# A change to a kernel

A Trainium2 kernel in raw Bass. Each change is traced through the code before it is run; then its result is given, and at the end why.

## The inputs

From the reference program:

~~~python
D_MODEL = 1024
BATCH = 1
SEQ = 256
DEPTH = 2
DEC_BATCH = 1
DEC_SEQ = 1024
PAST_LEN = 256
GRID_W = 64
HEAD_DIM = 64
A_HEADS = 8
A_KV_HEADS = 2
A_GROUP = A_HEADS // A_KV_HEADS
A_WIDTH = A_HEADS * HEAD_DIM
B_HEADS = 4
B_QK_DIM = 32
B_V_DIM = 64
B_WIDTH = B_HEADS * B_V_DIM
C_HEADS = 4
C_DK = 32
C_DV = 64
C_WIDTH = C_HEADS * C_DV
GATE_RANK = 16
GLA_TAU = 16.0
CHUNK = 64
D_MIX = A_WIDTH + B_WIDTH + C_WIDTH
Q_BLOCK = 128
ROPE_THETA = 10000.0
EPS = 1e-6
IN_SIZES = (A_WIDTH, A_KV_HEADS * HEAD_DIM, A_KV_HEADS * HEAD_DIM,
            B_HEADS * 2 * B_QK_DIM, B_HEADS * 2 * B_QK_DIM, B_WIDTH,
            C_HEADS * C_DK, C_HEADS * C_DK, C_WIDTH, 2 * GATE_RANK, D_MIX)
IN_WIDTH = sum(IN_SIZES)
kernel_name = 'hybrid_diffusion_parallel_heads_step'
~~~

The reference program's inputs, by name, type and shape:

~~~text
x_prompt: float32 [1, 256, 1024]
x_sample: float32 [1, 1024, 1024]
c: float32 [1, 1024]
cache_a_k: float32 [1, 2, 2, 256, 64]
cache_a_v: float32 [1, 2, 2, 256, 64]
cache_b_k: float32 [1, 2, 4, 256, 64]
cache_b_v: float32 [1, 2, 4, 256, 64]
state_c_fwd: float32 [1, 2, 4, 32, 64]
state_c_bwd: float32 [1, 2, 4, 32, 64]
c_ctx: float32 [1024]
w_mod: float32 [2, 1024, 3072]
b_mod: float32 [2, 3072]
g_pre: float32 [2, 1024]
g_post: float32 [2, 1024]
w_in: float32 [2, 1024, 3104]
w_out: float32 [2, 1024, 1024]
a_q_gain: float32 [2, 64]
a_k_gain: float32 [2, 64]
b_lambda_q1: float32 [2, 32]
b_lambda_k1: float32 [2, 32]
b_lambda_q2: float32 [2, 32]
b_lambda_k2: float32 [2, 32]
b_out_gain: float32 [2, 64]
c_gate_w_fwd: float32 [2, 16, 128]
c_gate_b_fwd: float32 [2, 128]
c_gate_w_bwd: float32 [2, 16, 128]
c_gate_b_bwd: float32 [2, 128]
c_out_gain: float32 [2, 64]
~~~

## The kernel

This version passes the check below. Parts that the changes do not touch are left out, as marked.

~~~python
from contextlib import ExitStack
import concourse.bass as bass
from concourse import mybir
F32 = mybir.dt.float32
F32R = mybir.dt.float32r
ACT = mybir.ActivationFunctionType
ALU = mybir.AluOpType
AX_X = mybir.AxisListType.X
P = 128
D_MODEL = 1024
DEPTH = 2
SEQ, DEC_SEQ, PAST = 256, 1024, 256
GRID_W = 64
HEAD_DIM = 64
A_HEADS, A_KV = 8, 2
B_HEADS, B_QK, B_V = 4, 32, 64
C_HEADS, C_DK, C_DV = 4, 32, 64
RANK, TAU = 16, 16.0
EPS = 1e-6
ROPE_THETA = 10000.0
KD = D_MODEL // P
TS = DEC_SEQ // P
TP = SEQ // P
T = TS + TP
TOK = T * P
NB = 512
Z_COLS = 3 * NB
C_COL0 = Z_COLS
LR_COL0 = C_COL0 + NB
U_COL0 = LR_COL0 + 2 * RANK
IN_WIDTH = U_COL0 + D_MODEL
BLOCKS = [("z", 2 * NB, NB), ("z", 0, NB), ("z", NB, NB), ("c", C_COL0, NB), ("lr", LR_COL0, P),
          ("u", U_COL0, NB), ("u", U_COL0 + NB, NB)]
Z_BLOCKS = 3
RING = 12
STAGES = 3
def tile_rows(t):
    return slice(t * P, (t + 1) * P)
class Chain:
    def __init__(self, eng, sem):
        self.eng, self.sem, self.n = eng, sem, 0
    def __call__(self, ins):
        self.n += 1
        ins.then_inc(self.sem, 1)
        self.eng.wait_ge(self.sem, self.n)
class ProjectionFront:
    def __init__(self, nc, ctx, l, io, per, s):
        self.l, self.io, self.per, self.s = l, io, per, s
        self.stage = ctx.enter_context(nc.sbuf_tensor("w_stage", [P, STAGES, NB], F32))
        self.xs = ctx.enter_context(nc.sbuf_tensor("x_tiles", [P, 2, D_MODEL], F32))
        self.xn = ctx.enter_context(nc.sbuf_tensor("x_normed", [P, D_MODEL], F32))
        self.ss = ctx.enter_context(nc.sbuf_tensor("x_stats", [P, 3, T], F32))
        self.tp = [ctx.enter_context(nc.psum_tensor(f"h_tr{i}", [P, KD, P], F32)) for i in range(2)]
    def load_x(self, sp, t):
        s, io = self.s, self.io
        if t >= 2:
            sp.wait_ge(s["p_xn"], t - 1)
        new, old, r = ((io["y_sample"], io["x_sample"], t * P) if t < TS
                       else (io["y_prompt"], io["x_prompt"], (t - TS) * P))
        with sp.If(self.l < 1):
            sp.dma_start(self.xs[:, t % 2, :], old[r:r + P, :]).then_inc(s[f"p_x{t % 2}"], 16)
        with sp.Else():
            sp.dma_start(self.xs[:, t % 2, :], new[r:r + P, :]).then_inc(s[f"p_x{t % 2}"], 16)
    def load_w(self, sp, first, end):
        s = self.s
        for n in range(first, min(end, KD * len(BLOCKS))):
            (_, c0, cols), k = BLOCKS[n // KD], n % KD
            if n >= STAGES:
                sp.wait_ge(s["p_wlo"], n - STAGES + 1)
            sp.dma_start(self.stage[:, n % STAGES, 0:cols],
                         self.io["w_in"][bass.ds(self.l, 1), k * P:(k + 1) * P, c0:c0 + cols].rearrange("a p n -> (a p) n")
                         ).then_inc(s[f"p_w{n % STAGES}"], 16)
    def square(self, act, t):
        s, ss = self.s, self.ss
        act.wait_ge(s[f"p_x{t % 2}"], 16 * (t // 2 + 1))
        if t:
            act.wait_ge(s["p_turned"], t)
        act.activation(self.xn[:, :], self.xs[:, t % 2, :], ACT.Square, accum_out=ss[:, 0, t:t + 1]).then_inc(s["p_sq"], 1)
        act.wait_ge(s["p_sq"], t + 1)
        act.activation(ss[:, 1, t:t + 1], ss[:, 0, t:t + 1], ACT.Sqrt, bias=self.per["eps"][:, :],
                       scale=1.0 / D_MODEL).then_inc(s["p_std"], 1)
    def norm_x(self, dve, t):
        s, ss = self.s, self.ss
        dve.wait_ge(s["p_std"], t + 1)
        dve.reciprocal(ss[:, 2, t:t + 1], ss[:, 1, t:t + 1]).then_inc(s["p_rstd"], 1)
        dve.wait_ge(s["p_rstd"], t + 1)
        dve.tensor_scalar(self.xn[:, :], self.xs[:, t % 2, :], ss[:, 2, t:t + 1], None, ALU.mult).then_inc(s["p_xn"], 1)
    def turn(self, pe, t):
        s = self.s
        pe.wait_ge(s["p_xn"], t + 1)
        if t >= 2:
            pe.wait_ge(s["p_h32"], t - 1)
        for k in range(KD):
            mm = pe.transpose(self.tp[t % 2][:, k, :], self.xn[:, k * P:(k + 1) * P], self.per["ident"][:, :])
        mm.then_inc(s["p_turned"], 1)
def modulation_block(nc, l, io, per, f, s):
    NT = 3 * KD
    WST, KH = 4, KD // 2
    CH = 3 * D_MODEL // NB
    MB = NB // P
    with ExitStack() as ctx:
        def sb(name, shape, dt=F32):
            return ctx.enter_context(nc.sbuf_tensor(name, shape, dt))
# ... lines 104 to 116 left out
        acc = [ctx.enter_context(nc.psum_tensor(f"mod_acc{i}", [P, NB], F32)) for i in range(2)]
        tr = ctx.enter_context(nc.psum_tensor("mod_tr", [P, NB], F32))
        col = ctx.enter_context(nc.psum_tensor("mod_col", [P, NT, 4], F32))
        block = ctx.enter_context(nc.Block())
        def layer(ap):
            return ap[bass.ds(l, 1)]
        @block.sync
        def _(sp):
            def load_w(i):
                c, k0 = i // 2, (i % 2) * KH
                if i >= WST:
                    sp.wait_ge(s["m_lo"], i - WST + 1)
                src = io["w_mod"][bass.ds(l, 1), k0 * P:(k0 + KH) * P, c * NB:(c + 1) * NB]
                sp.dma_start(wst[:, i % WST, :, :], src.rearrange("a (k p) n -> p (a k) n", p=P)).then_inc(s[f"m_w{i % WST}"], 16)
            for i in range(WST):
                load_w(i)
            sp.dma_start(rows[0:NT, :], layer(io["b_mod"]).rearrange("a (m p) -> (a m) p", p=P)).then_inc(s["m_small"], 16)
            sp.dma_start(rows[NT:NT + KD, :], layer(io["g_pre"]).rearrange("a (m p) -> (a m) p", p=P)).then_inc(s["m_small"], 16)
# ... lines 135 to 140 left out
            C = C_HEADS * C_DK
# ... lines 142 to 146 left out
            for i in range(WST, 2 * CH):
                load_w(i)
            f.load_x(sp, 0)
            f.load_x(sp, 1)
            f.load_w(sp, 0, STAGES)
        @block.tensor
        def _(pe):
            def turn(c):
                pe.wait_ge(s["m_evac"], c + 1)
                for m in range(MB):
                    mm = pe.transpose(col[:, c * MB + m, :], parts[:, c, m * P:(m + 1) * P], per["ident"][0:4, 0:4])
                mm.then_inc(s["m_turned"], 1)
            pe.wait_ge(s["m_cond"], 2)
            for i in range(2 * CH):
                c = i // 2
                pe.wait_ge(s["m_lo"], i + 1)
                if i % 2 == 0 and c >= 2:
                    pe.wait_ge(s["m_evac"], c - 1)
                for kk in range(KH):
                    for q, w in enumerate((w_hi, w_lo)):
                        mm = pe.matmul(acc[c % 2][:, :], cond[:, (i % 2) * KH + kk, :], w[:, i % 2, kk, :],
                                       start=(i % 2 == 0 and kk == 0 and q == 0), stop=(i % 2 == 1 and kk == KH - 1 and q == 1))
                mm.then_inc(s["m_used"], 1)
                if i % 2 and c:
                    turn(c - 1)
            f.turn(pe, 0)
# ... lines 173 to 176 left out
        def _(act):
            def hi(i):
                act.wait_ge(s[f"m_w{i % WST}"], 16 * (i // WST + 1))
                if i >= 2:
                    act.wait_ge(s["m_used"], i - 1)
                act.copy(w_hi[:, i % 2, :, :], wst[:, i % WST, :, :]).then_inc(s["m_hi"], 1)
            hi(0)
            hi(1)
            for c in range(CH):
# ... lines 186 to 189 left out
                act.wait_ge(s["m_used"], 2 * c + 2)
                act.copy(parts[:, c, :], acc[c % 2][0:4, :]).then_inc(s["m_evac"], 1)
                if c + 1 < CH:
                    hi(2 * c + 3)
# ... lines 194 to 225 left out
def projection_block(nc, l, io, per, f, s):
    with ExitStack() as ctx:
        def sb(name, shape, dt=F32):
            return ctx.enter_context(nc.sbuf_tensor(name, shape, dt))
# ... lines 230 to 234 left out
        h32 = sb("h32", [P, KD, P])
        zt = sb("z_raw", [P, 3, NB])
        zo = sb("z_out", [P, 3, NB])
        tm = sb("z_tmp", [P, 3, NB])
        hst = sb("head_stats", [P, 2, 3, A_HEADS])
        zp = [ctx.enter_context(nc.psum_tensor(f"z_acc{i}", [P, NB], F32)) for i in range(4)]
        block = ctx.enter_context(nc.Block())
        Zs, Us = io["Zs"], io["Us"]
        NW = KD * len(BLOCKS)
        def group(t):
            return 0 if t < TS else 1
        uses = []
        for b, (kind, _, _) in enumerate(BLOCKS):
            if kind in ("z", "u"):
                uses += [(b, kind, t) for t in range(T)]
            elif kind == "c":
                uses += [(b, f"cT{m}", tb) for m in range(2) for tb in range(3)] + [(b, "cv", t) for t in range(T)]
            else:
                uses += [(b, "lr", tb) for tb in range(3)]
        first_use = {b: min(i for i, u in enumerate(uses) if u[0] == b) for b in range(len(BLOCKS))}
        last_use = {b: max(i for i, u in enumerate(uses) if u[0] == b) for b in range(len(BLOCKS))}
        U_USE0 = first_use[len(BLOCKS) - 2]
        def new_stores(slot, i):
            return sum(2 for j in range(slot, i, 3) if j % T >= TS and BLOCKS[j // T][1] > 0)
        def tok_block(tb):
            return slice(tb * NB, min((tb + 1) * NB, TOK))
        def free_ring(eng, n):
            b, k = divmod(n - RING, KD)
            if k < KD - 1:
                eng.wait_ge(s["p_wfree"], b * (KD - 1) + k + 1)
            else:
                eng.wait_ge(s["p_acc"], last_use[b] + 1)
        @block.sync
        def _(sp):
            def store_z(b, t):
                i = b * T + t
                sp.wait_ge(s["p_zo"], i + 1)
                c0 = BLOCKS[b][1]
                sp.dma_start(Zs[tile_rows(t), c0:c0 + NB], zo[:, i % 3, :]).then_inc(s[f"p_out{i % 3}"], 16)
                if t >= TS:
                    rows = slice((t - TS) * P, (t - TS + 1) * P)
                    outs = {0: (), NB: (("new_a_k", 0, A_KV), ("new_a_v", A_KV * HEAD_DIM, A_KV)),
                            2 * NB: (("new_b_k", 0, B_HEADS), ("new_b_v", B_HEADS * B_V, B_HEADS))}[c0]
                    for name, c, heads in outs:
                        dst = io[name][bass.ds(l, 1), :, rows, :].rearrange("a h t d -> t (a h) d")
                        sp.dma_start(dst, zo[:, i % 3, c:c + heads * HEAD_DIM].rearrange("t (h d) -> t h d", h=heads)
                                     ).then_inc(s[f"p_new{i % 3}"], 16)
            def store_u(b, t):
                j = (b - len(BLOCKS) + 2) * T + t
                i = Z_BLOCKS * T + j
                sp.wait_ge(s["p_ev"], U_USE0 + j + 1)
                c0 = BLOCKS[b][1] - U_COL0
                sp.dma_start(Us[tile_rows(t), c0:c0 + NB], zo[:, i % 3, :]).then_inc(s[f"p_out{i % 3}"], 16)
            ahead = 4 + STAGES
            f.load_x(sp, 2)
            f.load_w(sp, STAGES, KD)
            f.load_x(sp, 3)
            for b, (kind, _, _) in enumerate(BLOCKS):
                f.load_w(sp, (b + 1) * KD, (b + 1) * KD + ahead)
                for t in range(T):
                    if b == 0 and t + 4 < T:
                        f.load_x(sp, t + 4)
                    if t == T - 2:
                        f.load_w(sp, (b + 1) * KD + ahead, (b + 2) * KD)
                    if kind == "z":
                        store_z(b, t)
                    elif kind == "u":
                        store_u(b, t)
            n = Z_BLOCKS * T + 2 * T
            for i in range(3):
                sp.wait_ge(s[f"p_out{i}"], 16 * len(range(i, n, 3)))
                sp.wait_ge(s[f"p_new{i}"], 16 * new_stores(i, Z_BLOCKS * T))
        @block.tensor
        def _(pe):
            def product(i, acc, lhs, rhs, b, w_first):
                if i >= 4:
                    pe.wait_ge(s["p_ev"], i - 3)
                last = i == last_use[b]
                for k in range(KD):
                    n = b * KD + k
                    slot = n % RING
                    if i == first_use[b]:
                        pe.wait_ge(s["p_wlo"], n + 1)
                    parts = ((h_hi, w_hi), (h_hi, w_lo), (h_lo, w_hi))
                    for q, (hh, ww) in enumerate(parts):
                        w_ap, h_ap = ww[:, slot, rhs if not w_first else lhs], hh[:, k, lhs if not w_first else rhs]
                        mm = pe.matmul(acc, w_ap if w_first else h_ap, h_ap if w_first else w_ap,
                                       start=(k == 0 and q == 0), stop=(k == KD - 1 and q == 2))
                        if last and q == 2 and k < KD - 1:
                            mm.then_inc(s["p_wfree"], 1)
                if last:
# ... lines 326 to 329 left out
            for i, (b, what, j) in enumerate(uses):
                acc = zp[i % 4]
                if b == 0:
                    pe.wait_ge(s["p_h"], j + 1)
                if what in ("z", "u"):
                    product(i, acc[:, :], tile_rows(j), slice(0, NB), b, False)
                elif what == "cv":
                    product(i, acc[:, 0:2 * P], tile_rows(j), slice(2 * P, 4 * P), b, False)
                else:
                    m = 0 if what == "lr" else int(what[2])
                    tb = tok_block(j)
                    product(i, acc[:, 0:tb.stop - tb.start], slice(m * P, (m + 1) * P), tb, b, True)
                if b == 0 and j + 2 < T:
                    f.turn(pe, j + 2)
        @block.scalar
        def _(act):
            def hi_h(t):
                act.wait_ge(s["p_h32"], t + 1)
                act.copy(h_hi[:, :, tile_rows(t)], h32[:, :, :]).then_inc(s["p_hhi"], 1)
            def hi_w(n):
                cols = BLOCKS[n // KD][2]
                act.wait_ge(s[f"p_w{n % STAGES}"], 16 * (n // STAGES + 1))
                if n >= RING:
                    free_ring(act, n)
                act.copy(w_hi[:, n % RING, 0:cols], stage[:, n % STAGES, 0:cols]).then_inc(s["p_whi"], 1)
            def evacuate(i):
                b, what, j = uses[i]
                act.wait_ge(s["p_acc"], i + 1)
                acc = zp[i % 4]
                if what == "z":
                    if i >= 3:
                        act.wait_ge(s["p_zo"], i - 2)
                    act.copy(zt[:, i % 3, :], acc[:, :]).then_inc(s["p_ev"], 1)
                elif what == "u":
                    q = Z_BLOCKS * T + i - U_USE0
                    act.wait_ge(s[f"p_out{q % 3}"], 16 * len(range(q % 3, q, 3)))
                    act.activation(zo[:, q % 3, :], acc[:, :], ACT.Silu).then_inc(s["p_ev"], 1)
                elif what == "cv":
                    act.copy(per["cv"][:, j, :], acc[:, 0:2 * P]).then_inc(s["p_ev"], 1)
                else:
                    tb = tok_block(j)
                    rows = 2 * RANK if what == "lr" else P
                    dst = per["lrT"] if what == "lr" else per["cqT"] if what == "cT0" else per["ckT"]
                    act.copy(dst[0:rows, tb], acc[0:rows, 0:tb.stop - tb.start]).then_inc(s["p_ev"], 1)
            def head_std(i):
                if BLOCKS[i // T][1] > NB:
                    return
                heads = A_HEADS if BLOCKS[i // T][1] == 0 else A_KV
                n = i - T + 1
                act.wait_ge(s["p_hss"], n)
                act.activation(hst[:, i % 2, 1, 0:heads], hst[:, i % 2, 0, 0:heads], ACT.Sqrt, bias=per["eps"][:, :],
                               scale=1.0 / HEAD_DIM).then_inc(s["p_hstd"], 1)
            for n in range(STAGES):
                hi_w(n)
            hi_h(0)
            hi_w(3)
            hi_w(4)
            hi_h(1)
            f.square(act, 2)
            for n in range(5, KD):
                hi_w(n)
            for i, (b, what, j) in enumerate(uses):
                if i == last_use[b] and b + 1 < len(BLOCKS):
                    for k in range(4, KD):
                        hi_w((b + 1) * KD + k)
                evacuate(i)
                if 0 < i <= Z_BLOCKS * T:
                    head_std(i - 1)
                if b == 0 and j + 2 < T:
                    hi_h(j + 2)
                    if j + 3 < T:
                        f.square(act, j + 3)
                if i == first_use[b] and b + 1 < len(BLOCKS):
                    for k in range(4):
                        hi_w((b + 1) * KD + k)
        @block.gpsimd
        def _(pool):
            for n in range(NW):
                cols = BLOCKS[n // KD][2]
                pool.wait_ge(s["p_whi"], n + 1)
                pool.tensor_tensor(w_lo[:, n % RING, 0:cols], stage[:, n % STAGES, 0:cols],
                                   w_hi[:, n % RING, 0:cols].bitcast(F32), ALU.subtract).then_inc(s["p_wlo"], 1)
        @block.vector
        def _(dve):
            do = Chain(dve, s["p_dve"])
            def affine(t):
                g = group(t)
                dve.wait_ge(s["p_turned"], t + 1)
                if t:
                    dve.wait_ge(s["p_h"], t)
                for k in range(KD):
                    ins = dve.tensor_scalar(h32[:, k, :], tp[t % 2][:, k, :], per["h_scale"][:, g, k:k + 1],
                                            per["h_shift"][:, g, k:k + 1], ALU.mult, ALU.add)
                ins.then_inc(s["p_h32"], 1)
            def lo_h(t):
                dve.wait_ge(s["p_hhi"], t + 1)
                dve.tensor_tensor(h_lo[:, :, tile_rows(t)], h32[:, :, :], h_hi[:, :, tile_rows(t)].bitcast(F32),
                                  ALU.subtract).then_inc(s["p_h"], 1)
            def heads_view(ap, heads):
                return ap.rearrange("p (h d) -> p h d", h=heads)
            def rope(dst, src, t, heads, half, cos, sin, tmp):
                d = heads_view(dst, heads)
                x = heads_view(src, heads)
                w = dst.shape[1] // heads
                c = cos[:, t, :].unsqueeze(1).broadcast_to([P, heads, w])
                do(dve.tensor_tensor(d, x, c, ALU.mult))
                x4 = src.rearrange("p (h g e f) -> p h g e f", h=heads, e=2, f=half)
                t4 = tmp.rearrange("p (h g e f) -> p h g e f", h=heads, e=2, f=half)
                s3 = sin[:, t, :].rearrange("p (g e f) -> p g e f", e=2, f=half)
                g = w // (2 * half)
                for e in range(2):
                    sn = s3[:, :, e, :].unsqueeze(1).broadcast_to([P, heads, g, half])
                    do(dve.tensor_tensor(t4[:, :, :, e, :], x4[:, :, :, 1 - e, :], sn, ALU.mult))
                return dve.tensor_tensor(dst, dst, tmp, ALU.add)
            def head_sums(i):
                c0 = BLOCKS[i // T][1]
                if c0 > NB:
                    return
                heads = A_HEADS if c0 == 0 else A_KV
                dve.wait_ge(s["p_ev"], i + 1)
                w = heads * HEAD_DIM
                do(dve.tensor_tensor(tm[:, 0, 0:w], zt[:, i % 3, 0:w], zt[:, i % 3, 0:w], ALU.mult))
                dve.tensor_reduce(hst[:, i % 2, 0, 0:heads], heads_view(tm[:, 0, 0:w], heads), AX_X,
                                  ALU.add).then_inc(s["p_hss"], 1)
            def finish_tile(i):
                b, t = divmod(i, T)
                c0 = BLOCKS[b][1]
                z, o = zt[:, i % 3, :], zo[:, i % 3, :]
                dve.wait_ge(s["p_ev"], i + 1)
                if i >= 3:
                    dve.wait_ge(s[f"p_out{i % 3}"], 16 * (i // 3))
                    if new_stores(i % 3, i):
                        dve.wait_ge(s[f"p_new{i % 3}"], 16 * new_stores(i % 3, i))
                if c0 <= NB:
                    heads = A_HEADS if c0 == 0 else A_KV
                    w = heads * HEAD_DIM
                    dve.wait_ge(s["p_hstd"], i - T + 1)
                    do(dve.reciprocal(hst[:, i % 2, 2, 0:heads], hst[:, i % 2, 1, 0:heads]))
                    zv = heads_view(z[:, 0:w], heads)
                    do(dve.tensor_tensor(heads_view(tm[:, 1, 0:w], heads), zv,
                                         hst[:, i % 2, 2, 0:heads].unsqueeze(2).broadcast_to([P, heads, HEAD_DIM]), ALU.mult))
                    gain = per["gains"][:, 0 if c0 == 0 else 1, :].unsqueeze(1).broadcast_to([P, heads, HEAD_DIM])
                    if t < TS:
                        do(dve.tensor_tensor(heads_view(tm[:, 2, 0:w], heads), heads_view(tm[:, 1, 0:w], heads), gain, ALU.mult))
                        last = rope(o[:, 0:w], tm[:, 2, 0:w], t, heads, 16, per["cosA"], per["sinA"], tm[:, 1, 0:w])
                    else:
                        last = dve.tensor_tensor(heads_view(o[:, 0:w], heads), heads_view(tm[:, 1, 0:w], heads), gain, ALU.mult)
                    if c0 == NB:
                        do(last)
                        do(dve.tensor_copy(o[:, P:2 * P], z[:, P:2 * P]))
                        if t < TS:
                            last = rope(o[:, 2 * P:NB], z[:, 2 * P:NB], t, 2 * B_HEADS, 8, per["cosB"], per["sinB"], tm[:, 1, 0:2 * P])
                        else:
                            last = dve.tensor_copy(o[:, 2 * P:NB], z[:, 2 * P:NB])
                else:
                    do(dve.tensor_copy(o[:, 2 * P:NB], z[:, 2 * P:NB]))
                    if t < TS:
                        last = rope(o[:, 0:2 * P], z[:, 0:2 * P], t, 2 * B_HEADS, 8, per["cosB"], per["sinB"], tm[:, 1, 0:2 * P])
                    else:
                        last = dve.tensor_copy(o[:, 0:2 * P], z[:, 0:2 * P])
                last.then_inc(s["p_zo"], 1)
# ... lines 491 to 495 left out
            for i, (b, what, j) in enumerate(uses):
                if b == 0 and j + 2 < T:
                    affine(j + 2)
                    lo_h(j + 2)
# ... lines 500 to 505 left out
CHUNK = 64
NC_S, NC_P = DEC_SEQ // CHUNK, SEQ // CHUNK
S_SLOTS = NC_S + 1 + NC_P + 1
def gla_block(nc, l, io, per, mid, att, s):
    CD, CV = C_HEADS * C_DK, C_HEADS * C_DV
    with ExitStack() as ctx:
        def sb(name, shape, dt=F32):
            return ctx.enter_context(nc.sbuf_tensor(name, shape, dt))
        def ps(name):
            return ctx.enter_context(nc.psum_tensor(name, [P, NB], F32))
# ... lines 516 to 533 left out
        def slot0(t):
            return 0 if t < TS else NC_S + 1
        def step_of(d, t, c):
            n = 2 * (t if t < TS else t - TS) + c
            chunks = NC_S if t < TS else NC_P
            return n if d == 0 else chunks - 1 - n
# ... lines 540 to 568 left out
            def running_sums(t):
                if t >= 2:
                    pe.wait_ge(s["g_exp"], t - 1)
                for d in range(2):
                    mm = pe.matmul(cum_ps[t % 2][:, d * P:(d + 1) * P], gate[:, t, d * CD:(d + 1) * CD], per["tri"][:, d, :],
                                   start=True, stop=True)
                mm.then_inc(s["g_cum"], 1)
# ... lines 576 to 624 left out
            def blockdiag(t):
                b = t % 2
                pool.wait_ge(s["g_qt"], t + 1)
                if t >= 2:
                    pool.wait_ge(s["g_at"], 2 * t - 2)
                for d in range(2):
                    ins = pool.tensor_tensor(qbd[:, b, d, :, :], qt[:, t, d, :].unsqueeze(1).broadcast_to([P, C_HEADS, P]),
                                             per["bdmask"][:, :].unsqueeze(2).broadcast_to([P, C_HEADS, P]), ALU.mult)
                ins.then_inc(s["g_qbd"], 1)
# ... lines 634 to 694 left out
            def both(ap):
                return ap.unsqueeze(1).broadcast_to([P, 2, P])
            def scale_qk(t):
                b = t % 2
                dve.wait_ge(s["g_exp"], t + 1)
                if t >= 2:
                    dve.wait_ge(s["g_at"], 2 * t - 2)
                q, k = both(per["cqT"][:, tile_rows(t)]), both(per["ckT"][:, tile_rows(t)])
                dve.scalar_tensor_tensor(out=qt[:, t, :, :], in0=q, scalar=float(C_DK) ** -0.5, in1=ex[:, b, 0, :, :],
                                         op0=ALU.mult, op1=ALU.mult).then_inc(s["g_qt"], 1)
                dve.tensor_tensor(kt[:, b, 0, :, :], k, ex[:, b, 1, :, :], ALU.mult)
                dve.tensor_tensor(kt[:, b, 1, :, :], k, ex[:, b, 2, :, :], ALU.mult).then_inc(s["g_mul"], 1)
            def advance(d, t, c):
                n = slot0(t) + step_of(d, t, c)
                do(dve.scalar_tensor_tensor(out=st[:, d, n + 1, :], in0=st[:, d, n, :], scalar=el[:, t, d, c:c + 1],
                                            in1=st[:, d, n + 1, :], op0=ALU.mult, op1=ALU.add))
# ... lines 711 to 734 left out
            def join(n):
                t = backward[n]
                dve.wait_ge(s["g_inter"], n + 1)
                dve.tensor_tensor(oc[:, t, :], cum_ps[n % 2][:, 0:CV], oi[:, t, :], ALU.add).then_inc(s["g_oc"], 1)
# ... lines 739 to 748 left out
KT = (PAST + DEC_SEQ + SEQ) // P
KT_S = (PAST + DEC_SEQ) // P
KEYS = KT * P
ATT_STEPS = KT_S + 1
PREP = 30
PREP_AT = (3, 3, 4, 4, 4, 3, 3, 3, 3, 0, 0)
PREP_Q, PREP_MAX, PREP_LAST = 3, 6, 27
HALF = 5
QK_W = {"A": HEAD_DIM, "B": B_QK}
SPLIT_CHAIN = {"A": 4, "B": 5}
def attention_front(nc, ctx):
    def sb(name, shape, dt=F32):
        return ctx.enter_context(nc.sbuf_tensor(name, shape, dt))
    return {
        "kraw": {u: sb(f"k_raw{u}", [P, KT, QK_W[u]]) for u in "AB"},
        "qraw": {u: sb(f"q_raw{u}", [P, T, QK_W[u]]) for u in "AB"},
        "v": {u: sb(f"v{u}", [P, KT, HEAD_DIM + 1]) for u in "AB"},
        "kst": {u: sb(f"k_stack{u}", [P, KT, P], F32R) for u in "AB"},
        "qst": {u: sb(f"q_stack{u}", [P, T, P], F32R) for u in "AB"},
        "qst2": sb("q_stackA2", [P, T, P], F32R)}
def load_part(sp, s, l, io, u, dst, h, what, sem):
    w = HEAD_DIM if what == "v" else QK_W[u]
    if u == "A":
        kv = h // (A_HEADS // A_KV)
        c = {"q": h * HEAD_DIM, "k": A_HEADS * HEAD_DIM + kv * HEAD_DIM,
             "v": (A_HEADS + A_KV) * HEAD_DIM + kv * HEAD_DIM}[what]
    else:
        base, nb = (A_HEADS + 2 * A_KV) * HEAD_DIM, B_HEADS * 2 * B_QK
        c = {"q": base + h * B_QK, "k": base + nb + h * B_QK, "v": base + 2 * nb + (h // 2) * B_V}[what]
    src = io["Zs"][:, bass.ds(c, w)].rearrange("(t p) d -> p t d", p=P)
    first = 0 if what == "q" else PAST // P
    sp.dma_start(dst[:, first:, 0:w], src).then_inc(s[sem], 16)
    if what != "q":
        cache = io[f"cache_{u.lower()}_{what}"]
        head = h // (A_HEADS // A_KV) if u == "A" else h // 2
        c0 = (h % 2) * B_QK if (u == "B" and what == "k") else 0
        src = cache[bass.ds(l, 1), bass.ds(head, 1), :, bass.ds(c0, w)].rearrange("a b (t p) d -> p (a b t) d", p=P)
        sp.dma_start(dst[:, 0:first, 0:w], src).then_inc(s[sem], 16)
def load_qk(sp, s, l, io, att, u, h):
    load_part(sp, s, l, io, u, att["kraw"][u], h, "k", f"a_raw{u}")
    load_part(sp, s, l, io, u, att["qraw"][u], h, "q", f"a_raw{u}")
def load_v(sp, s, l, io, att, u, h):
    load_part(sp, s, l, io, u, att["v"][u], h, "v", f"a_v{u}")
def split(pool, s, per, att, u, h, chain0):
    n = [0]
    def do(ins):
        n[0] += 1
        ins.then_inc(s["a_pool"], 1)
        pool.wait_ge(s["a_pool"], chain0 + n[0])
    def copy(dst, src):
        one = per["one"][:, :].unsqueeze(2).broadcast_to(list(src.shape))
        return pool.tensor_tensor(dst, src, one, ALU.mult)
# ... lines 801 to 815 left out
def attention_block(nc, l, io, per, mid, att, s):
    A, B = "A", "B"
    W = {A: HEAD_DIM, B: B_QK}
    KR = {A: P, B: 3 * B_QK + 2}
    SCALE = {A: float(HEAD_DIM) ** -0.5, B: float(B_QK) ** -0.5}
    with ExitStack() as ctx:
        def sb(name, shape, dt=F32):
            return ctx.enter_context(nc.sbuf_tensor(name, shape, dt))
# ... lines 824 to 834 left out
        sc = [ctx.enter_context(nc.psum_tensor(f"scores{i}", [P, 2, NB], F32)) for i in range(2)]
        ob = ctx.enter_context(nc.psum_tensor("att_out", [P, 2, NB], F32))
        wk = [ctx.enter_context(nc.psum_tensor(f"work{i}", [P, NB], F32)) for i in range(2)]
        block = ctx.enter_context(nc.Block())
        m_cols = {A: qst2[:, :, HEAD_DIM:HEAD_DIM + 2], B: qst[B][:, :, 3 * B_QK:KR[B]]}
        TURNS = A_HEADS
        def step0(u, h):
            return h * 2 * ATT_STEPS + (0 if u == A else ATT_STEPS)
        def unit(u, h):
            return 2 * h + (0 if u == A else 1)
        @block.sync
        def _(sp):
            with sp.Fori(0, TURNS - 1) as h:
                for u in (A, B):
                    sp.wait_ge(s[f"a_split{u}"], h + 1)
                    load_qk(sp, s, l, io, att, u, h + 1)
                    sp.wait_ge(s["a_pv"], step0(u, h) + ATT_STEPS)
                    load_v(sp, s, l, io, att, u, h + 1)
        @block.gpsimd
        def _(pool):
            nA, nB = SPLIT_CHAIN[A], SPLIT_CHAIN[B]
            with pool.Fori(0, TURNS - 1) as h:
                pool.wait_ge(s["a_work"], PREP * (unit(A, h) + 1))
                split(pool, s, per, att, A, h + 1, (h + 1) * (nA + nB))
                pool.wait_ge(s["a_work"], PREP * (unit(B, h) + 1))
                split(pool, s, per, att, B, h + 1, (h + 1) * (nA + nB) + nA)
        @block.tensor
        def _(pe):
            def prep(u, h, i):
                p = unit(u, h)
                bank = wk[i % 2]
                first_unit = isinstance(h, int) and h == 0 and u == A
                if i < 2:
                    if not first_unit:
                        pe.wait_ge(s["a_wkdve"], (PREP - PREP_MAX) * p - 1 + i)
                elif i < PREP_MAX:
                    pe.wait_ge(s["a_wkact"], PREP_MAX * p + i - 1)
                elif i < PREP_MAX + 2:
                    pe.wait_ge(s["a_wkact"], PREP_MAX * p + PREP_MAX)
                else:
# ... lines 875 to 879 left out
                if i < PREP_Q:
                    for j in range(4):
                        mm = pe.matmul(bank[:, j * P:(j + 1) * P], kst[u][:, 4 * i + j, :], per["ident_r"][:, :],
                                       start=True, stop=True)
                elif i < PREP_MAX or i >= PREP_LAST:
                    g = i - (PREP_Q if i < PREP_MAX else PREP_LAST)
                    src = qst2 if u == A and i >= PREP_LAST else qst[u]
                    for t in range(4 * g, min(4 * g + 4, T)):
                        mm = pe.matmul(bank[:, (t - 4 * g) * P:(t - 4 * g + 1) * P], src[:, t, :], per["ident_r"][:, :],
# ... lines 889 to 901 left out
            def scores(u, h, j):
                n = step0(u, h) + j
                if not (isinstance(h, int) and h == 0 and u == A and j < 2):
                    pe.wait_ge(s["a_exp"], n - 1)
                if j == 0:
# ... lines 907 to 919 left out
            def weigh(u, h, j, part):
# ... lines 921 to 932 left out
                for t, probs, key in work:
                    o = ob[:, t // HALF, (t % HALF) * (HEAD_DIM + 1):(t % HALF + 1) * (HEAD_DIM + 1)]
                    mm = pe.matmul(o, probs, v[u][:, key, :], start=(j == 0 and t % HALF == 0),
                                   stop=(j == KT_S - 1 or (j == KT_S and key == KT - 1)), skip_group_check=True)
                if part == 1:
                    mm.then_inc(s["a_pv"], 1)
            def run_unit(u, h, nxt):
                def prep_uses(first, n):
                    for i in range(first, first + n):
                        prep(*nxt, i)
                def scores_ahead(j):
                    if j + 2 < ATT_STEPS:
                        scores(u, h, j + 2)
                    elif nxt:
                        scores(*nxt, j + 2 - ATT_STEPS)
                done = 0
                for j in range(ATT_STEPS):
                    n = PREP_AT[j] if nxt else 0
                    if j == 0:
# ... lines 952 to 955 left out
                        weigh(u, h, j, 1)
                    elif done < PREP_LAST:
                        prep_uses(done, (n + 1) // 2)
                        weigh(u, h, j, 0)
# ... lines 960 to 979 left out
        def _(act):
# ... lines 981 to 993 left out
            def exps(u, h, j):
                n = step0(u, h) + j
                b = (j + (0 if u == A else ATT_STEPS)) % 2
                act.wait_ge(s["a_scores"], n + 1)
                if j == 2:
                    act.wait_ge(s["a_pv"], n - 1)
                if j < KT_S:
                    act.activation(pr[:, b, :], sc[b][:, :, :].rearrange("p c n -> p (c n)"), ACT.Exp,
                                   scale=SCALE[u]).then_inc(s["a_exp"], 1)
                else:
                    act.activation(pr[:, b, :].rearrange("p (c n) -> p c n", c=2)[:, :, 0:SEQ], sc[b][:, :, 0:SEQ], ACT.Exp,
                                   scale=SCALE[u]).then_inc(s["a_exp"], 1)
            def run_unit(u, h, nxt):
                for j in range(ATT_STEPS):
                    exps(u, h, j)
                    if nxt and j < 2:
                        for i in range(3 * j, 3 * j + 3):
                            stand(*nxt, i)
                    if not nxt and j == ATT_STEPS // 2:
                        act.wait_ge(s["g_css"], 1)
                        act.activation(stats[:, 1, :, :], stats[:, 0, :, :], ACT.Sqrt, bias=per["eps"][:, :],
                                       scale=1.0 / C_DV).then_inc(s["g_cstd"], 1)
# ... lines 1016 to 1024 left out
            def own(u, h, n):
                return 2 * unit(u, h) + n
# ... lines 1027 to 1049 left out
            def output(u, h):
                p = unit(u, h)
                o = ob[:, :, 0:HALF * (HEAD_DIM + 1)].rearrange("p b (t e) -> p b t e", e=HEAD_DIM + 1)
                dve.wait_ge(s["a_pv"], step0(u, h) + ATT_STEPS)
                dve.reciprocal(rs[:, :, :], o[:, :, :, HEAD_DIM]).then_inc(s["a_rs"], 1)
                dve.wait_ge(s["a_rs"], p + 1)
                if u == A:
                    dst = mid["oa"][:, :, bass.ds(h * HEAD_DIM, HEAD_DIM)].rearrange("p (b t) e -> p b t e", b=2)
                else:
                    dst = mid["ob"][:, bass.ds(h, 1), :, :].rearrange("p a (b t) e -> p (a b) t e", b=2)
                r = rs[:, :, :].unsqueeze(3).broadcast_to([P, 2, HALF, HEAD_DIM])
                dve.tensor_tensor(dst, o[:, :, :, 0:HEAD_DIM], r, ALU.mult).then_inc(s["a_out"], 1)
            def gla_norm():
                do = Chain(dve, s["g_norm"])
                oc = mid["oc"]
                do(dve.tensor_tensor(csq[:, :, :], oc[:, :, :], oc[:, :, :], ALU.mult))
                dve.tensor_reduce(stats[:, 0, :, :], csq[:, :, :].rearrange("p t (h e) -> p t h e", h=C_HEADS), AX_X,
                                  ALU.add).then_inc(s["g_css"], 1)
                dve.wait_ge(s["g_cstd"], 1)
                do(dve.reciprocal(stats[:, 2, :, :], stats[:, 1, :, :]))
                o4 = oc[:, :, :].rearrange("p t (h e) -> p (t h) e", h=C_HEADS)
                r3 = stats[:, 2, :, :].rearrange("p t h -> p (t h)").unsqueeze(2).broadcast_to([P, T * C_HEADS, C_DV])
                do(dve.tensor_tensor(o4, o4, r3, ALU.mult))
                do(dve.tensor_tensor(o4, o4, per["gains"][:, 3, :].unsqueeze(1).broadcast_to([P, T * C_HEADS, C_DV]), ALU.mult))
# ... lines 1074 to 1086 left out
def output_block(nc, l, io, per, mid, s):
    BV = B_HEADS * B_V
    AW = A_HEADS * HEAD_DIM
    with ExitStack() as ctx:
        def sb(name, shape, dt=F32):
            return ctx.enter_context(nc.sbuf_tensor(name, shape, dt))
# ... lines 1093 to 1108 left out
        tp = [ctx.enter_context(nc.psum_tensor(f"m_tr{i}", [P, KD, P], F32)) for i in range(2)]
        yp = [ctx.enter_context(nc.psum_tensor(f"y_acc{i}", [P, D_MODEL], F32)) for i in range(2)]
        block = ctx.enter_context(nc.Block())
        def group(t):
            return 0 if t < TS else 1
        @block.sync
        def _(sp):
            def load_tile(t):
                if t >= 2:
                    sp.wait_ge(s["o_mix"], t - 1)
                sp.dma_start(su[:, t % 2, :], io["Us"][tile_rows(t), :]).then_inc(s[f"o_su{t % 2}"], 16)
                if t >= 2:
                    sp.wait_ge(s["o_y"], t - 1)
                new, old, r = ((io["y_sample"], io["x_sample"], t * P) if t < TS
                               else (io["y_prompt"], io["x_prompt"], (t - TS) * P))
                with sp.If(l < 1):
                    sp.dma_start(xt[:, t % 2, :], old[r:r + P, :]).then_inc(s[f"o_x{t % 2}"], 16)
                with sp.Else():
                    sp.dma_start(xt[:, t % 2, :], new[r:r + P, :]).then_inc(s[f"o_x{t % 2}"], 16)
            def store(t):
                dst, r = (io["y_sample"], t * P) if t < TS else (io["y_prompt"], (t - TS) * P)
                sp.wait_ge(s["o_y"], t + 1)
                sp.dma_start(dst[r:r + P, :], yt[:, t % 2, :]).then_inc(s[f"o_st{t % 2}"], 16)
# ... lines 1132 to 1145 left out
        def _(pe):
# ... lines 1147 to 1151 left out
            def turn(t):
                pe.wait_ge(s["o_mix"], t + 1)
                if t >= 2:
                    pe.wait_ge(s["o_mlo"], t - 1)
                for k in range(KD):
                    mm = pe.transpose(tp[t % 2][:, k, :], mx[:, k * P:(k + 1) * P], per["ident"][:, :])
                mm.then_inc(s["o_turned"], 1)
            turn(0)
            turn(1)
            for t in range(T):
# ... lines 1162 to 1166 left out
                for c in range(2):
                    cols = slice(c * NB, (c + 1) * NB)
                    for k in range(KD):
                        if t == 0:
                            pe.wait_ge(s["o_wlo"], k + 1)
                        for q, (mm_, ww) in enumerate(((m_hi, w_hi), (m_hi, w_lo), (m_lo, w_hi))):
                            mm = pe.matmul(yp[t % 2][:, cols], mm_[:, t % 2, k, :], ww[:, k, cols],
                                           start=(k == 0 and q == 0), stop=(k == KD - 1 and q == 2))
                mm.then_inc(s["o_acc"], 1)
                if t + 2 < T:
                    turn(t + 2)
        @block.scalar
        def _(act):
            def b_std(t):
                act.wait_ge(s["o_bss"], t + 1)
                act.activation(bst[:, t % 2, 1, :], bst[:, t % 2, 0, :], ACT.Sqrt, bias=per["eps"][:, :],
                               scale=1.0 / B_V).then_inc(s["o_bstd"], 1)
            def hi(t):
                act.wait_ge(s["o_turned"], t + 1)
                if t >= 2:
                    act.wait_ge(s["o_acc"], t - 1)
                act.copy(m_hi[:, t % 2, :, :], tp[t % 2][:, :, :]).then_inc(s["o_mhi"], 1)
            def w_split(k):
                act.wait_ge(s[f"o_w{k % 2}"], 16 * (k // 2 + 1))
                act.copy(w_hi[:, k, :], wst[:, k % 2, :]).then_inc(s["o_whi"], 1)
# ... lines 1192 to 1205 left out
            for t in range(T):
# ... lines 1207 to 1209 left out
                if t >= 2:
                    act.wait_ge(s[f"o_st{t % 2}"], 16 * (t // 2))
                act.activation(yt[:, t % 2, :], yp[t % 2][:, :], ACT.Square, accum_out=yst[:, 0, t:t + 1]).then_inc(s["o_sq"], 1)
                act.wait_ge(s["o_sq"], t + 1)
                act.activation(yst[:, 1, t:t + 1], yst[:, 0, t:t + 1], ACT.Sqrt, bias=per["eps"][:, :],
# ... lines 1215 to 1225 left out
            def b_diff(t):
                o = mid["ob"]
                if t >= 2:
                    dve.wait_ge(s["o_mix"], t - 1)
                do(dve.scalar_tensor_tensor(out=bo[:, t % 2, :, :], in0=o[:, 1::2, t, :], scalar=per["neg_lam"][:, 0:1],
                                            in1=o[:, 0::2, t, :], op0=ALU.mult, op1=ALU.add))
                do(dve.tensor_tensor(bsq[:, :, :], bo[:, t % 2, :, :], bo[:, t % 2, :, :], ALU.mult))
                dve.tensor_reduce(bst[:, t % 2, 0, :], bsq[:, :, :], AX_X, ALU.add).then_inc(s["o_bss"], 1)
# ... lines 1234 to 1246 left out
            def lo(t):
                dve.wait_ge(s["o_mhi"], t + 1)
                dve.tensor_tensor(m_lo[:, t % 2, :, :], tp[t % 2][:, :, :], m_hi[:, t % 2, :, :].bitcast(F32),
                                  ALU.subtract).then_inc(s["o_mlo"], 1)
            def w_lo_part(k):
                dve.wait_ge(s["o_whi"], k + 1)
                dve.tensor_tensor(w_lo[:, k, :], wst[:, k % 2, :], w_hi[:, k, :].bitcast(F32), ALU.subtract).then_inc(s["o_wlo"], 1)
            def finish(t):
                b, g = t % 2, group(t)
                dve.wait_ge(s["o_std"], t + 1)
                do(dve.reciprocal(yst[:, 2, t:t + 1], yst[:, 1, t:t + 1]))
                dve.wait_ge(s["o_gpcopy"], 2)
                dve.scalar_tensor_tensor(out=yt[:, b, :], in0=yp[b][:, :], scalar=yst[:, 2, t:t + 1], in1=gp[:, g, :],
                                         op0=ALU.mult, op1=ALU.mult).then_inc(s["o_y1"], 1)
                dve.wait_ge(s["o_y1"], t + 1)
                dve.wait_ge(s[f"o_x{b}"], 16 * (t // 2 + 1))
                dve.tensor_tensor(yt[:, b, :], yt[:, b, :], xt[:, b, :], ALU.add).then_inc(s["o_y"], 1)
# ... lines 1264 to 1284 left out
def prologue_block(nc, io, per, s):
    with ExitStack() as ctx:
        crow = ctx.enter_context(nc.sbuf_tensor("cond_rows", [2 * KD, P], F32))
        tr = ctx.enter_context(nc.psum_tensor("cond_tr", [P, NB], F32))
# ... lines 1289 to 1297 left out
        def _(sp):
            for dst, src in loads:
                sp.dma_start(dst, src).then_inc(s["c_load"], 16)
        @block.vector
        def _(dve):
            dve.memset(per["eps"][:, :], EPS).then_inc(s["c_set"], 1)
            dve.memset(per["gate_w"][:, :], 0.0).then_inc(s["c_set"], 1)
            dve.memset(per["lrT"][2 * RANK:2 * RANK + 1, :], 1.0).then_inc(s["c_set"], 1)
            dve.memset(per["one"][:, :], 1.0).then_inc(s["c_set"], 1)
            dve.wait_ge(s["c_load"], 16 * len(loads))
            dve.tensor_copy(per["ident_r"][:, :], per["ident"][:, :]).then_inc(s["c_set"], 1)
            dve.wait_ge(s["c_set"], 5)
        @block.tensor
        def _(pe):
            pe.wait_ge(s["c_load"], 16 * len(loads))
            pe.transpose(tr[:, 0:2 * KD], crow[:, :], per["ident"][0:2 * KD, 0:2 * KD]).then_inc(s["c_tr"], 1)
        @block.scalar
        def _(act):
            act.wait_ge(s["c_tr"], 1)
            act.activation(per["cond"][:, :, :].rearrange("p k g -> p g k"), tr[:, 0:2 * KD].rearrange("p (g k) -> p g k", g=2),
                           ACT.Silu).then_inc(s["c_silu"], 1)
            act.wait_ge(s["c_silu"], 1)
SEMS = (["c_load", "c_set", "c_tr", "c_silu"]
        + ["m_small", "m_used", "m_tr", "m_dot", "m_exp", "m_dve"] + ["m_hi", "m_lo", "m_evac", "m_turned", "m_cond"] + [f"m_w{i}" for i in range(4)]
        + ["p_x0", "p_x1", "p_xn", "p_wlo", "p_whi", "p_zo", "p_ev", "p_turned", "p_h32", "p_hhi", "p_h", "p_acc", "p_wfree",
           "p_sq", "p_std", "p_hss", "p_hstd", "p_rstd", "p_dve"]
        + ["g_zero", "g_st0", "g_chain", "g_new", "g_min", "g_pre", "g_gate", "g_exp", "g_cum", "g_mul", "g_k2t", "g_tr", "g_am",
           "g_at", "g_dsm", "g_ds", "g_oi", "g_o", "g_oc", "g_inter", "g_act", "g_abs", "g_ln", "g_css", "g_cstd", "g_dve", "g_norm", "g_qbd", "g_qt", "g_bwd"]
        + ["a_ones", "a_rawA", "a_rawB", "a_vA", "a_vB", "a_splitA", "a_splitB", "a_pv", "a_pool", "a_work", "a_wkdve", "a_wkact",
           "a_nm", "a_exp", "a_scores", "a_out", "a_own", "a_rs"]
        + ["o_mix", "o_su0", "o_su1", "o_y", "o_x0", "o_x1", "o_st0", "o_st1", "o_wlo", "o_w0", "o_w1", "o_diag", "o_gp", "o_mlo",
           "o_turned", "o_gpcopy", "o_y1", "o_acc", "o_bss", "o_bstd", "o_mhi", "o_whi", "o_sq", "o_std", "o_dve"]
        + [f"p_w{i}" for i in range(STAGES)] + [f"p_out{i}" for i in range(3)] + [f"p_new{i}" for i in range(3)])
def program(nc, io):
    with ExitStack() as ctx:
        def sb(name, shape, dt=F32):
            return ctx.enter_context(nc.sbuf_tensor(name, shape, dt))
        s = {n: ctx.enter_context(nc.semaphore(n)) for n in SEMS}
# ... lines 1336 to 1345 left out
        io["Zs"] = nc.dram_tensor("z_scratch", [TOK, Z_COLS], F32).ap()
        io["Us"] = nc.dram_tensor("u_scratch", [TOK, D_MODEL], F32).ap()
        prologue_block(nc, io, per, s)
        with nc.Fori(0, DEPTH) as l:
# ... lines 1350 to 1353 left out
            with ExitStack() as branch:
                mid = {n: branch.enter_context(nc.sbuf_tensor(n, shape, F32)) for n, shape in (
                    ("oa", [P, T, A_HEADS * HEAD_DIM]), ("ob", [P, 2 * B_HEADS, T, B_V]), ("oc", [P, T, C_HEADS * C_DV]))}
                with ExitStack() as front:
                    att = attention_front(nc, front)
# ... lines 1359 to 1362 left out
_OUTS = {"y_prompt": (1, SEQ, D_MODEL), "y_sample": (1, DEC_SEQ, D_MODEL),
         "new_a_k": (1, DEPTH, A_KV, SEQ, HEAD_DIM), "new_a_v": (1, DEPTH, A_KV, SEQ, HEAD_DIM),
         "new_b_k": (1, DEPTH, B_HEADS, SEQ, 2 * B_QK), "new_b_v": (1, DEPTH, B_HEADS, SEQ, B_V),
         "new_state_c_fwd": (1, DEPTH, C_HEADS, C_DK, C_DV), "new_state_c_bwd": (1, DEPTH, C_HEADS, C_DK, C_DV)}
# ... lines 1367 to 1374 left out
    def rope(d):
        half = d // 4
        freq = (f(ROPE_THETA) ** (-np.arange(half, dtype=f) / f(half))).astype(f)
        cos, sin = [], []
        for pos in (t // GRID_W, t % GRID_W):
            ang = pos.astype(f)[:, None] * freq[None, :]
            cos += [np.cos(ang), np.cos(ang)]
            sin += [-np.sin(ang), np.sin(ang)]
        return np.stack([np.concatenate(cos, 1), np.concatenate(sin, 1)]).astype(f)
# ... lines 1384 to 1386 left out
def kernel(**inputs):
# ... lines 1388 to 1392 left out
    for name, a in {**inputs, **shape_constants()}.items():
        a = np.ascontiguousarray(a)
        arrays[f"in_{name}"] = a
        io[name] = nc.dram_tensor(f"in_{name}", a.shape, mybir.dt.from_np(a.dtype), kind="ExternalInput").ap()
    for name, shape in _OUTS.items():
        io[name] = nc.dram_tensor(f"out_{name}", shape, F32, kind="ExternalOutput").ap()
# ... lines 1399 to 1407 left out
~~~

## The check

Each version is built for the chip and then run in the instruction-level simulator with its race detector on. The run must end, and the outputs must be finite and agree with the reference within bounds. A version can fail by a data race, a semaphore race, a deadlock, NaN or inf, wrong values, a read of memory that it has not written, or a refusal by the build. The simulator fills memory that was never written with NaN and refuses most reads of bytes that still belong to an earlier tile.

## Change 1, to the kernel above

~~~diff
--- before.py
+++ after.py
@@ -33,7 +33,7 @@
           ("u", U_COL0, NB), ("u", U_COL0 + NB, NB)]
 Z_BLOCKS = 3
 RING = 12
-STAGES = 3
+STAGES = 4
 def tile_rows(t):
     return slice(t * P, (t + 1) * P)
 class Chain:
@@ -285,17 +285,15 @@
                 sp.wait_ge(s["p_ev"], U_USE0 + j + 1)
                 c0 = BLOCKS[b][1] - U_COL0
                 sp.dma_start(Us[tile_rows(t), c0:c0 + NB], zo[:, i % 3, :]).then_inc(s[f"p_out{i % 3}"], 16)
-            ahead = 4 + STAGES
             f.load_x(sp, 2)
             f.load_w(sp, STAGES, KD)
             f.load_x(sp, 3)
             for b, (kind, _, _) in enumerate(BLOCKS):
-                f.load_w(sp, (b + 1) * KD, (b + 1) * KD + ahead)
                 for t in range(T):
                     if b == 0 and t + 4 < T:
                         f.load_x(sp, t + 4)
-                    if t == T - 2:
-                        f.load_w(sp, (b + 1) * KD + ahead, (b + 2) * KD)
+                    if t == (2 if b == 0 else 0):
+                        f.load_w(sp, (b + 1) * KD, (b + 2) * KD)
                     if kind == "z":
                         store_z(b, t)
                     elif kind == "u":
@@ -359,6 +357,11 @@
                 if what == "z":
                     if i >= 3:
                         act.wait_ge(s["p_zo"], i - 2)
+                    if BLOCKS[b][1] <= NB:
+                        w = (A_HEADS if BLOCKS[b][1] == 0 else A_KV) * HEAD_DIM
+                        if i > T:
+                            act.wait_ge(s["p_hss"], i - T)
+                        act.activation(tm[:, 0, 0:w], acc[:, 0:w], ACT.Square)
                     act.copy(zt[:, i % 3, :], acc[:, :]).then_inc(s["p_ev"], 1)
                 elif what == "u":
                     q = Z_BLOCKS * T + i - U_USE0
@@ -382,7 +385,6 @@
             for n in range(STAGES):
                 hi_w(n)
             hi_h(0)
-            hi_w(3)
             hi_w(4)
             hi_h(1)
             f.square(act, 2)
@@ -448,7 +450,6 @@
                 heads = A_HEADS if c0 == 0 else A_KV
                 dve.wait_ge(s["p_ev"], i + 1)
                 w = heads * HEAD_DIM
-                do(dve.tensor_tensor(tm[:, 0, 0:w], zt[:, i % 3, 0:w], zt[:, i % 3, 0:w], ALU.mult))
                 dve.tensor_reduce(hst[:, i % 2, 0, 0:heads], heads_view(tm[:, 0, 0:w], heads), AX_X,
                                   ALU.add).then_inc(s["p_hss"], 1)
             def finish_tile(i):
~~~

### Trace

1. The diff, hunk by hunk.
 - `STAGES = 4`: the tensor `w_stage` becomes [P, 4, 512] F32, so 8192 instead of 6144 bytes a partition. The semaphores `p_w0`..`p_w3` come from the `SEMS` line, and `n % STAGES` and `n // STAGES` change everywhere.
 - Projection sync queue: `ahead` and the `load_w` before the t loop go. All eight loads of block b+1 move inside the loop, at t = 2 for b = 0 and at t = 0 otherwise.
 - `evacuate`: ScalarE now squares the accumulator into `tm[:, 0, 0:w]` for blocks with c0 <= NB, with a new wait on `p_hss`.
 - Scalar prologue: `hi_w(3)` goes.
 - `head_sums`: the VectorE square into `tm[:, 0]` goes, with its Chain increment and wait on `p_dve`.

2. Stage count. `for n in range(STAGES): hi_w(n)` now covers 0, 1, 2, 3, and `hi_w(4)` follows `hi_h(0)`. The loop `range(5, KD)` covers 5, 6, 7. Each n of block 0 is therefore copied once and in order, so `p_whi` still counts n + 1. The modulation block's `f.load_w(sp, 0, STAGES)` issues 0 to 3, and the projection's `f.load_w(sp, STAGES, KD)` issues 4 to 7. Neither a gap nor a repeat appears.

3. Slot reuse. Load n waits for `p_wlo >= n - STAGES + 1`. For n = 4 that is 1, meaning pool has subtracted chunk 0, after the scalar copy of chunk 0 that `p_whi` ordered. For n = 7 it is 4. For n = 15 it is 12, and for the last, n = 55, it is 52. Slot n % 4 was last used by chunk n - 4, so the wait covers the right readers. The scalar wait for n = 8 is `p_w0 >= 16 * 3`, met by the loads of n = 0, 4 and 8. The extra 2048 bytes a partition cannot be placed in a total here, because many allocations are left out.

4. The moved loads: do they still arrive before anyone must have them? Write out the sync queue for b = 0 with T = 10.
 - `f.load_x(sp, 2)`, loads 4 to 7, `f.load_x(sp, 3)`.
 - t = 0: `load_x(4)`, no load_w since 0 != 2, then `store_z(0, 0)`, which waits `p_zo >= 1`.
 - t = 1: `load_x(5)`, no load_w, then `store_z(0, 1)`, which waits `p_zo >= 2`.
 - t = 2: `load_x(6)`, then loads 8 to 15.
 
 Load 8 is thus issued only after the wait `p_zo >= 2` has passed. Before the change loads 8 to 14 stood ahead of the whole t loop.

5. The scalar queue over the same stretch. The prologue ends with `hi_w(7)`. At i = 0, b = 0, j = 0:
 - `i == last_use[b]` is false, since last_use[0] = 9.
 - `evacuate(0)` waits `p_acc >= 1`. Block 0 has c0 = 1024 > NB, so no square. The copy brings `p_ev` to 1.
 - `0 < i` is false, so no head_std.
 - `hi_h(2)`, then `f.square(act, 3)`.
 - `if i == first_use[b] and b + 1 < len(BLOCKS)` is true, since first_use[0] = 0: `hi_w(8)` to `hi_w(11)`.
 
 `hi_w(8)` executes `act.wait_ge(s["p_w0"], 48)`. Only loads 0 and 4 have been issued on that semaphore, giving 32. `evacuate(1)` lies behind this wait in the scalar program.

6. Does `p_zo` reach 2 without `evacuate(1)`? `p_zo` is incremented at the end of `finish_tile(i)`, and the second increment belongs to i = 1. That function begins with `dve.wait_ge(s["p_ev"], i + 1)`, so `p_ev >= 2`. In every printed line `p_ev` rises only in `evacuate`, once per use, and after `evacuate(0)` it is 1. The VectorE lines 500 to 505, which call `finish_tile`, are left out, but their order cannot remove the wait inside the function.

7. Could the scalar queue stop earlier than i = 0's `hi_w(8)`, or could another queue issue load 8? `hi_h(2)` needs `p_h32 >= 3`, from `affine(2)`, which needs `p_turned >= 3`. TensorE issues `f.turn(pe, 2)` after product 0, and `norm_x(2)` can follow `square(2)` once `load_x(2)` has landed. `square(3)` needs `p_x1 >= 32`, from `load_x(3)`, issued before the t loop. So the queue reaches `hi_w(8)` with its needs met. `f.load_w` for n = 8 to 15 is called only at the t = 2 place on sync. The cycle is closed: scalar waits for load 8, sync waits for `p_zo` 2, VectorE waits for `p_ev` 2, and `p_ev` 2 is behind scalar's wait.

8. Does the t = 2 choice have a cause that removes this? It puts `load_x(4)` to `load_x(6)` ahead of the loads, which suits `square`, but two stores with `p_zo` waits go ahead as well. With t = 0 for b >= 1, the load for block b+1 comes before that block's first store, so later blocks do not show this first cycle. They are never reached.

9. The square in `evacuate`. ScalarE reads PSUM `zp[i % 4]` after `p_acc`, and writes fp32 into SBUF, which it may do. At i = 10 (block 1, t = 0) there is no wait, and no earlier reader of `tm[:, 0]`. At i = 11 it waits `p_hss >= 1`, the reduce of tile 10. At i = 29 it waits 19, the reduce of tile 28. `finish_tile` uses only `tm[:, 1]` and `tm[:, 2]`. The reduce waits `p_ev >= i + 1`, set by the copy issued after the square on the same engine. The Trainium skill's PSUM page calls the ScalarE queue strict FIFO; it does not say outright that the copy's completion covers the square's last write. The widths agree: 512 for c0 = 0 and 128 for c0 = NB, as in `head_sums`.

10. Removing the Chain step in `head_sums`: `Chain` counts its own n, so `p_dve` targets shrink consistently. `tm[:, 0, 0:w]` now has its writer under the same name on ScalarE, before the reduce.

11. Weighing. The cycle of steps 4 to 7 rests on printed lines, does not depend on timing, and is met in the first layer, in block 0, long before the new square runs at i = 10. The completion order of step 9 is at most a later doubt. The forecast is that the run stops with ScalarE at `p_w0`, sync at `p_zo` and VectorE at `p_ev`, each waiting on the next.

Verdict before the run: it deadlocks (chance of passing: 3 in 100).

### Result

The version deadlocked.

~~~text
DeadlockException: Deadlock detected!
simulate(): machine quiescent with 31 timeline(s) still parked — deadlock:
  core 0 I-1184: parked on SemWait { wait: SyncWait { sync_type: semaphore, id: 121, ant_name: Some("p_xn"), wait_mode: sem_ge_imm, wait_value: Some(5), wait_reg: None }, receive_overhead_ns: 12 }
  core 0 I-2984: parked on SemWait { wait: SyncWait { sync_type: semaphore, id: 211, ant_name: Some("p_w0"), wait_mode: sem_ge_imm, wait_value: Some(48), wait_reg: None }, receive_overhead_ns: 8 }
  core 0 I-3448: parked on SemWait { wait: SyncWait { sync_type: semaphore, id: 123, ant_name: Some("p_whi"), wait_mode: sem_ge_imm, wait_value: Some(9), wait_reg: None }, receive_overhead_ns: 35 }
[cut]
~~~

## Trying a fix

Steps 4 to 7 found it: `p_w0` 48 is `hi_w(8)` lacking load 8, and `p_whi` 9 is the pool behind it. `p_xn` 5 fits `turn(4)` starving. The message is cut before any `p_zo` line. Loads 8 to 15 must precede `store_z(0, 0)`.

~~~diff
--- before.py
+++ after.py
@@ -293,5 +293,5 @@
                     if b == 0 and t + 4 < T:
                         f.load_x(sp, t + 4)
-                    if t == (2 if b == 0 else 0):
+                    if t == 0:
                         f.load_w(sp, (b + 1) * KD, (b + 2) * KD)
                     if kind == "z":
~~~

Load 8 now follows only `load_x(4)`, whose `p_xn` 3 comes from `square(2)` in the prologue. Load 15 waits for `p_wlo` 12, which `hi_w(11)` brings at i = 0 without `evacuate(1)`; later blocks start their loads after the same stores as before. The build already placed the larger stage. The remaining risk is the square in `evacuate`, never run so far: its completion is covered only by the copy behind it, a form already used with one increment for several VectorE writes. Chance of passing: 88 in 100.

The patched version passed the check.

The pass confirms that moving the block 0 loads to t = 0 breaks the cycle; the patched version was not run on a chip. The patch cures the fault but gives up part of the t = 2 placement: `load_x(5)` and `load_x(6)` now queue behind loads 8 to 15. "must precede `store_z(0, 0)`" is too strong for loads 12 to 15, which ScalarE first waits for at i = 9. For loads 8 to 11 the printed lines prove only that they must precede `store_z(0, 1)`; whether they must precede `store_z(0, 0)` too rests on where the left-out lines 500 to 505 call `finish_tile(0)`. "follows only `load_x(4)`" omits the earlier loads of the queue.

## Why change 1 failed

The rule comes from the code: each program runs in order, so a load that ScalarE waits for at i = 0 may not stand behind a store whose result needs ScalarE's work at i = 1. Before the change, `f.load_w(sp, (b + 1) * KD, (b + 1) * KD + ahead)` stood before the t loop and kept loads 8 to 14 ahead of every store; load 15, which ScalarE first waits for at i = 9, came at t = 8.

A second cycle waited at t = 2: `load_x(6)` depends on `square(4)`, which is also behind `hi_w(8)`. The patch opens it too.

The Trainium skill's hang page lists unsatisfiable semaphore waits as a cause of hangs, so a chip would hang too (not run).

The trace in hindsight. Steps 4 to 6 decided it. A weak claim, made in steps 7 and 11, is that VectorE waits at `p_ev`, a guess over left-out lines. In use 1, `affine(3)` and `lo_h(3)` stand first in the printed loop, and `lo_h(3)` waits for `p_hhi` at 4, from `hi_h(3)`, also behind `hi_w(8)`. VectorE likely parks there, and the cycle still closes. If the left-out lines call `finish_tile(0)` only after `lo_h(3)`, sync parks at `p_zo` 1, not at the `p_zo` 2 of step 7. Step 7 did not follow TensorE to `turn(4)`. Step 8 is wrong that `load_x(6)` ahead of the loads suits `square`: it waits for `p_xn` 5, which is the second cycle above. The square of step 9 stays in the patched version, where the simulator accepted it. That settles nothing about the chip.

To carry over. When loads move behind stores on an in-order queue, check that no store or load ahead of them waits on work that another engine has queued behind its own wait for those loads.
